# Fourier phase: rebalancing PSUM evacuation between the scalar and vector engines, with the short left-over unit moved to another bank

A Trainium2 kernel in raw Bass, reviewed for correctness before it was run.

## The reference

~~~python
import math
import jax, jax.numpy as jnp
from jax import lax
import numpy as np
D_MODEL = 1024
BATCH = 1
SEQ = 512
DEPTH = 1
DEC_BATCH = 1
DEC_SEQ = 2048
PAST_LEN = 128
MIX_WIDTH = D_MODEL
FOURIER_WIDTH = D_MODEL // 2
N_FOURIER_GROUPS = 4
FOURIER_GROUP = FOURIER_WIDTH // N_FOURIER_GROUPS
HEAD_DIM = 64
N_HEADS = (MIX_WIDTH - FOURIER_WIDTH) // HEAD_DIM
N_KV_HEADS = 2
Q_PER_KV = N_HEADS // N_KV_HEADS
ATTN_WIDTH = N_HEADS * HEAD_DIM
KV_WIDTH = N_KV_HEADS * HEAD_DIM
IN_WIDTH = FOURIER_WIDTH + ATTN_WIDTH + 2 * KV_WIDTH
WINDOW = 128
BLOCK = 128
D_FF = 4 * D_MODEL
LN_EPS = 1e-5
DEEPNORM_ALPHA = (2.0 * DEPTH) ** 0.25
DEEPNORM_BETA = (8.0 * DEPTH) ** -0.25
NEG_BIG = -1e30
kernel_name = 'hymba_fnet_swa_alibi_deepnorm_encoder'
def layer_norm(x, g, b):
    xf = x.astype(jnp.float32)
    mu = jnp.mean(xf, axis=-1, keepdims=True)
    var = jnp.mean(jnp.square(xf - mu), axis=-1, keepdims=True)
    y = (xf - mu) * lax.rsqrt(var + LN_EPS) * g.astype(jnp.float32) + b.astype(jnp.float32)
    return y.astype(x.dtype)
def alibi_slopes():
    h = jnp.arange(N_HEADS, dtype=jnp.float32)
    return jnp.exp2(-8.0 * (h + 1.0) / N_HEADS)
def fourier_mix(u, w_fourier):
    B, S, _ = u.shape
    ug = u.reshape(B, S, N_FOURIER_GROUPS, FOURIER_GROUP).astype(jnp.float32)
    f = jnp.real(jnp.fft.fft2(ug, axes=(1, 3), norm='ortho')).astype(u.dtype)
    out = jnp.einsum('bsgc,gcd->bsgd', f, w_fourier)
    return out.reshape(B, S, FOURIER_WIDTH)
def windowed_attention(q, k, v, sink_logits):
    B, S, _ = q.shape
    nb = S // BLOCK
    qb = q.reshape(B, nb, BLOCK, N_KV_HEADS, Q_PER_KV, HEAD_DIM)
    def band(t):
        t = t.reshape(B, S, N_KV_HEADS, HEAD_DIM)
        tp = jnp.pad(t, ((0, 0), (WINDOW, WINDOW), (0, 0), (0, 0)))
        tp = tp.reshape(B, nb + 2, BLOCK, N_KV_HEADS, HEAD_DIM)
        return jnp.concatenate([tp[:, :-2], tp[:, 1:-1], tp[:, 2:]], axis=2)
    kb = band(k)
    vb = band(v)
    scale = 1.0 / math.sqrt(HEAD_DIM)
    scores = jnp.einsum('bnqkgd,bnskd->bnkgqs', qb, kb,
                        preferred_element_type=jnp.float32) * scale
    qi = jnp.arange(BLOCK)
    si = jnp.arange(3 * BLOCK)
    rel = si[None, :] - WINDOW - qi[:, None]
    dist = jnp.abs(rel).astype(jnp.float32)
    key_pos = jnp.arange(nb)[:, None] * BLOCK + si[None, :] - WINDOW
    valid = (jnp.abs(rel) <= WINDOW)[None, :, :] & ((key_pos >= 0) & (key_pos < S))[:, None, :]
    slopes = alibi_slopes().reshape(N_KV_HEADS, Q_PER_KV)
    scores = scores - slopes[:, :, None, None] * dist
    scores = jnp.where(valid[None, :, None, None], scores, NEG_BIG)
    sink = sink_logits.astype(jnp.float32).reshape(N_KV_HEADS, Q_PER_KV)[None, None, :, :, None, None]
    m = jnp.maximum(jnp.max(scores, axis=-1, keepdims=True), sink)
    p = jnp.exp(scores - m)
    denom = jnp.sum(p, axis=-1, keepdims=True) + jnp.exp(sink - m)
    probs = (p / denom).astype(v.dtype)
    out = jnp.einsum('bnkgqs,bnskd->bnqkgd', probs, vb)
    return out.reshape(B, S, ATTN_WIDTH)
def encoder_layer(x, w_in, w_fourier, sink_logits, w_out, ln_mix_g, ln_mix_b,
                  w_ff1, w_ff2, ln_ffn_g, ln_ffn_b):
    proj = x @ w_in
    c1 = FOURIER_WIDTH
    c2 = c1 + ATTN_WIDTH
    c3 = c2 + KV_WIDTH
    u = proj[..., :c1]
    q = proj[..., c1:c2]
    k = proj[..., c2:c3]
    v = proj[..., c3:]
    heads = jnp.concatenate([fourier_mix(u, w_fourier),
                             windowed_attention(q, k, v, sink_logits)], axis=-1)
    x = layer_norm(DEEPNORM_ALPHA * x + heads @ w_out, ln_mix_g, ln_mix_b)
    h = jnp.square(jax.nn.relu(x @ w_ff1))
    x = layer_norm(DEEPNORM_ALPHA * x + h @ w_ff2, ln_ffn_g, ln_ffn_b)
    return x
def trunk(x, ln_emb_g, ln_emb_b, w_in, w_fourier, sink_logits, w_out, ln_mix_g, ln_mix_b,
          w_ff1, w_ff2, ln_ffn_g, ln_ffn_b):
    x = layer_norm(x, ln_emb_g, ln_emb_b)
    for l in range(DEPTH):
        x = encoder_layer(x, w_in[l], w_fourier[l], sink_logits[l], w_out[l],
                          ln_mix_g[l], ln_mix_b[l], w_ff1[l], w_ff2[l],
                          ln_ffn_g[l], ln_ffn_b[l])
    return x
def setup_inputs(seed: int = 0) -> dict:
    key = jax.random.key(seed)
    ks = jax.random.split(key, 16)
    f32 = jnp.float32
    nrm = lambda k, shape, s: jax.random.normal(k, shape, f32) * s
    return {
        'x_prompt': nrm(ks[0], (BATCH, SEQ, D_MODEL), 1.0),
        'x_sample': nrm(ks[1], (DEC_BATCH, DEC_SEQ, D_MODEL), 1.0),
        'ln_emb_g': 1.0 + nrm(ks[2], (D_MODEL,), 0.02),
        'ln_emb_b': nrm(ks[3], (D_MODEL,), 0.02),
        'w_in': nrm(ks[4], (DEPTH, D_MODEL, IN_WIDTH), D_MODEL ** -0.5),
        'w_fourier': nrm(ks[5], (DEPTH, N_FOURIER_GROUPS, FOURIER_GROUP, FOURIER_GROUP), FOURIER_GROUP ** -0.5),
        'sink_logits': nrm(ks[6], (DEPTH, N_HEADS), 0.5),
        'w_out': nrm(ks[7], (DEPTH, MIX_WIDTH, D_MODEL), DEEPNORM_BETA * MIX_WIDTH ** -0.5),
        'ln_mix_g': 1.0 + nrm(ks[8], (DEPTH, D_MODEL), 0.02),
        'ln_mix_b': nrm(ks[9], (DEPTH, D_MODEL), 0.02),
        'w_ff1': nrm(ks[10], (DEPTH, D_MODEL, D_FF), D_MODEL ** -0.5),
        'w_ff2': nrm(ks[11], (DEPTH, D_FF, D_MODEL), DEEPNORM_BETA * D_FF ** -0.5),
        'ln_ffn_g': 1.0 + nrm(ks[12], (DEPTH, D_MODEL), 0.02),
        'ln_ffn_b': nrm(ks[13], (DEPTH, D_MODEL), 0.02),
    }
def reference(x_prompt, x_sample, ln_emb_g, ln_emb_b, w_in, w_fourier, sink_logits, w_out,
              ln_mix_g, ln_mix_b, w_ff1, w_ff2, ln_ffn_g, ln_ffn_b):
    y_prompt = trunk(x_prompt, ln_emb_g, ln_emb_b, w_in, w_fourier, sink_logits, w_out,
                     ln_mix_g, ln_mix_b, w_ff1, w_ff2, ln_ffn_g, ln_ffn_b)
    y_sample = trunk(x_sample, ln_emb_g, ln_emb_b, w_in, w_fourier, sink_logits, w_out,
                     ln_mix_g, ln_mix_b, w_ff1, w_ff2, ln_ffn_g, ln_ffn_b)
    return (y_prompt, y_sample)
_drawn_inputs = setup_inputs
def setup_inputs(seed=0):
    import zlib
    import numpy as np
    out = dict(_drawn_inputs(seed))
    spreads = {}
    factors = {'ln_emb_b': 2.796,
     'sink_logits': 8.0,
     'ln_mix_g': 7.653,
     'ln_mix_b': 7.287,
     'ln_ffn_g': 8.284,
     'ln_ffn_b': 7.924}
    for name, (base, spread) in spreads.items():
        noise = np.random.default_rng([zlib.crc32(name.encode()), seed]).standard_normal(out[name].shape)
        drawn = base * np.exp(spread * noise) if base else spread * noise
        out[name] = __import__('jax').numpy.asarray(drawn.astype(out[name].dtype))
    for name, factor in factors.items():
        out[name] = (out[name] * factor).astype(out[name].dtype)
    return out
~~~

## The kernel before

This version passed the check below.

Parts that the change does not touch are left out, as marked.

~~~python
import itertools
import math
from contextlib import ExitStack
import numpy as np
import concourse.bass as bass
from concourse import mybir
F32 = mybir.dt.float32
F32R = mybir.dt.float32r
ACT = mybir.ActivationFunctionType
ALU = mybir.AluOpType
P = 128
D = 1024
KT = D // P
SEQS = ((0, 512), (512, 2048))
TOK = sum(s for _, s in SEQS)
GRP = 512
NG = TOK // GRP
TPG = GRP // P
NT = TOK // P
FOUR = 512
NFG = 4
FOURIER_HALF = P // 2
HD = 64
NH = 8
NKV = 2
QPK = NH // NKV
IN_W = FOUR + NH * HD + 2 * NKV * HD
KROW = NH * HD
VROW = KROW + NKV * HD
FROW = VROW + NKV * HD
UNITS = IN_W // P
FF = 4 * D
EPS = 1e-5
ALPHA = 2.0 ** 0.25
QSCALE = -1.0 / math.sqrt(HD)
BIG = 1e30
UP_GROUPS = ((0, 512), (1024, 384), (1792, 384))
UP_ORDER = (("P1", "A11", "B11"), ("P6", "S2", "T2"), ("P2", "A12", "B21"), ("P5", "S1", "T1"), ("P7", "S3", "T3"),
            ("P4", "A22", "T4"), ("P3", "S4", "B22"))
DOWN_ORDER = (("P1", "A11", "B11"), ("P6", "S2", "T2"), ("P2", "A12", "B21"), ("P7", "S3", "T3"), ("P5", "S1", "T1"),
              ("P4", "A22", "T4"), ("P3", "S4", "B22"))
H_ORDER = ("A11", "A12", "A22", "S1", "S2", "S3", "S4")
T_ORDER = ("T1", "T3", "T4", "T2")
X_SLOT = {b: j for j, (_, _, b) in enumerate(UP_ORDER)}
def first_pair(g):
    return sum(half // P for _, half in UP_GROUPS[:g])
def pair_of(q):
    g = max(g for g in range(len(UP_GROUPS)) if first_pair(g) <= q)
    return g, q - first_pair(g)
def split_mm(tensor, out, w_hi, w_lo, m_hi, m_lo, first, last, again=False):
    tensor.matmul(out, w_lo, m_hi, start=first, stop=False, skip_group_check=again)
    tensor.matmul(out, w_hi, m_lo, start=False, stop=False, skip_group_check=again)
# ... lines 53 to 56 left out
class Phase:
# ... lines 58 to 64 left out
    def sb(self, name, shape, dt=F32):
        return self.ctx.enter_context(self.nc.sbuf_tensor(f"{self.phase}_{name}", shape, dt))
    def ps(self, name, shape):
        return self.ctx.enter_context(self.nc.psum_tensor(f"{self.phase}_{name}", shape, F32))
    def sem(self, name):
        self.used.append(self.nc.alloc_semaphore(f"{self.phase}_{name}"))
# ... lines 71 to 73 left out
def embed_project(nc, held, x, ln_g, ln_b, w_in, ident, ident_d, xn_d, proj_d, w2_d, t_d, w1_d, ws_d, k_raw, place, load_mixing,
                  load_short_unit, load_sine_unit, load_table, stage_st, short_parts):
    FC = 3 * P
    REST = IN_W - FC
    with ExitStack() as ctx:
# ... lines 79 to 100 left out
        WR = len(w_rest)
# ... lines 102 to 116 left out
        PLAIN = FROW - FC
# ... lines 118 to 126 left out
        def _(sp):
# ... lines 128 to 157 left out
            def store_up(p):
                sp.wait_ge(quad_done, 4 * (NG - 1) + p + 1)
                to = ws_d[p * P:(p + 1) * P, :].rearrange("p (l h c) -> p l h c", l=2, h=2)
                for h in range(2):
                    sp.dma_start(to[:, :, 1 - h, :], quad[:, p, 2 * h:2 * h + 2, :]).then_inc(t_st[p], 16)
            def body(g, more, first=False):
                for j in range(TPG):
# ... lines 165 to 238 left out
        def _(dve):
# ... lines 240 to 341 left out
            for i, (raw, hi, lo) in enumerate(first_tables):
# ... lines 343 to 349 left out
                if i == 1:
                    dve.wait_ge(u_short_ld, 48)
                    fold_short(dve, u_short, half_fold, ends, bias).then_inc(short_folded, 1)
            dve.wait_ge(u_sine_ld, 64)
            fold_sine(dve, u_sine, half_fold, sine_folds)
# ... lines 355 to 395 left out
        def _(pe):
            pe.sem_inc(turned, KT)
            pe.wait_ge(ident_in, 16)
            def body(g, first):
# ... lines 400 to 415 left out
                for i, m in enumerate(order(first)):
# ... lines 417 to 419 left out
                    for k in range(KT):
# ... lines 421 to 424 left out
                        if i == 0:
                            pe.wait_ge(xt_done, g * KT + k + 1)
                        cols = slice(m * P, (m + 1) * P)
                        mm = split_mm(pe, out, w_hi[:, k, cols], w_lo[:, k, cols], xt_hi[:, k, :],
                                      xt_lo[:, k, :], k == 0, k == KT - 1)
# ... lines 430 to 433 left out
def half_sums(u, n, op):
    q, half = n // 4, n // 2
    return [(u[..., 1:q + 1], u[..., n - 1:n - 1 - q:-1], op),
            (u[..., half - 1:half - 1 - q:-1], u[..., half + 1:half + 1 + q], op)]
def end_terms(dve, ends, bias, e, u, size):
    count = u.shape[1] if len(u.shape) == 3 else 1
    first, middle = (u[:, :, at] if len(u.shape) == 3 else u[:, at:at + 1] for at in (0, size // 2))
    dve.tensor_tensor(ends[:, e:e + count, 0], first, middle, ALU.add)
    dve.tensor_tensor(ends[:, e:e + count, 1], first, middle, ALU.subtract)
    dve.drain()
    dve.tensor_scalar(bias[:, e:e + count, :], ends[:, e:e + count, :], 1.0 / math.sqrt(size), None, ALU.mult)
def fold_short(dve, u_short, half_fold, ends, bias):
    size = SEQS[0][1]
    halves = half_fold.rearrange("p h (i s) -> p h i s", i=4)
    parts = ((slice(0, 2), ALU.subtract), (slice(2, 4), ALU.add))
    for tiles, op in parts:
        for h, (a, b, _) in enumerate(half_sums(u_short[:, tiles, :], size, op)):
            dve.tensor_tensor(halves[:, h, tiles, :], a, b, op)
    end_terms(dve, ends, bias, 0, u_short[:, 2:4, :], size)
    dve.drain()
    to = u_short.rearrange("p i t -> p (i t)")[:, 0:1024].rearrange("p (k i s) -> p k i s", k=2, i=4)
    for kind in range(2):
        for tiles, op in parts:
            op = op if kind == 0 else {ALU.add: ALU.subtract, ALU.subtract: ALU.add}[op]
            last = dve.tensor_tensor(to[:, kind, tiles, :], halves[:, 0, tiles, :], halves[:, 1, tiles, :], op)
    return last
def fold_sine(dve, u, half_fold, to):
    q = SEQS[1][1] // 4
    low, high = u
# ... lines 463 to 466 left out
    for kind in range(2):
        dve.tensor_tensor(to[:, kind, :], half_fold[:, 0, :], half_fold[:, 1, :], ALU.add if kind else ALU.subtract)
def fourier(nc, held, proj_d, mixing, ident, u_short, sine_folds, short_table, tables, raw_tables, t_ld, folding, heads_d, stage_st,
            out_st, load_keys_values, load_queries):
    SHORT, LONG = (size for _, size in SEQS)
    ODD, HALF = 512, LONG // 8
    COUNT, WIDE, STEP = even_columns(LONG)
    EVEN = COUNT * STEP
    _, WIDE0, EVEN0 = even_columns(SHORT)
    ODD0 = SHORT // 4
    W, W0 = 2 * (EVEN + ODD), 2 * (EVEN0 + ODD0)
    COS_AT = (0, EVEN + ODD)
    SIN_AT = (EVEN + 2 * ODD, EVEN)
    COS0_AT = (0, EVEN0 + ODD0)
    SIN0_AT = (EVEN0 + 2 * ODD0, EVEN0)
    units = ["short", "sine0", "sine1", "left_short", "left", "cosine0", "cosine1"]
    N = len(units)
    LEFT_ROW = (HD, 0, HD + 32, 32)
    BY_ACT, BY_DVE = range(0, 5), (0, 5, 6)
    ENDS = {0: 0, 3: 2, 4: 3, 5: 4, 6: 5}
    with ExitStack() as ctx:
        al = Phase(nc, ctx, "b", held)
        chan, wf, in_ld = mixing
        half_fold, ends, bias = folding
        t_last = al.sb("t_last", [P, 2, 2, W], F32R)
        tables = [*tables, *((t_last[:, i, 0, :], t_last[:, i, 1, :]) for i in range(2))]
        z_hi = al.sb("z_hi", [P, 2, 2, 512], F32R)
        z_lo = al.sb("z_lo", [P, 2, 2, 512], F32R)
        u_a, u_b = al.sb("u_a", [P, LONG]), al.sb("u_b", [P, LONG])
        u_left = al.sb("u_left", [P, LONG + SHORT])
        y_short = al.sb("y_short", [P, NFG, EVEN0 + ODD0])
        y_long = al.sb("y_long", [P, NFG, EVEN + ODD])
        mix = al.sb("mix", [P, NFG, 2, P])
        heads_more = [al.sb(f"heads{i}", [P, LONG]) for i in range(2)]
        bank = al.ps("bank", [P, 8, 512])
        u_cos0, u_flat = u_short, u_short.rearrange("p i t -> p (i t)")
        place = [u_flat, None, u_b[:], u_left[:, LONG:], u_left[:, 0:LONG], u_flat, u_a[:]]
        out = [heads_more[0][:], u_b[:], u_left[:, 0:LONG], heads_more[0][:], heads_more[1][:]]
        t_hi_done, t_split = al.sem("t_hi_done"), al.sem("t_split")
        left_zero, fold_done = al.sem("left_zero"), al.sem("fold_done")
        u_ld = [None, *al.sems("u_ld", N - 1)]
        U_LD = {"sine0": 32, "sine1": 32, "left_short": 64, "left": 64, "cosine0": 16, "cosine1": 16}
        turned, z_hi_done, z_split = al.sem("turned"), al.sem("z_hi_done"), al.sem("z_split")
        mix_made, mix_done = al.sem("mix_made"), al.sem("mix_done")
        summed, y_act, y_dve, y_zero = al.sem("summed"), al.sem("y_act"), al.sem("y_dve"), al.sem("y_zero")
        mixed_short, short_act, short_dve = al.sem("mixed_short"), al.sem("short_act"), al.sem("short_dve")
        mixed_long, long_act, long_dve = al.sem("mixed_long"), al.sem("long_act"), al.sem("long_dve")
# ... lines 514 to 516 left out
        def folds(n):
            if n == 1:
                return sine_folds
            return place[n][:, 0:2 * (ODD0 if units[n] == "left_short" else 512)].rearrange("p (k s) -> p k s", k=2)
        def is_short(n):
            return units[n] in ("short", "left_short")
        def y_read(n, part):
            return ([(y_act, 2 * n + part + 1)] if n in BY_ACT else []) + (
                [(y_dve, 2 * BY_DVE.index(n) + part + 1)] if n in BY_DVE else [])
        def mix_bank(i):
            return 2 + 3 * (1 - i % 2)
        @block.sync
        def _(sp):
            tok0, size = SEQS[1]
            tok, tok_short = slice(tok0, tok0 + size), slice(SEQS[0][0], SEQS[0][0] + SHORT)
            def rows(at, count, cols):
                return proj_d[FROW + at:FROW + at + count, cols]
            def load_sines(i, u, loaded):
                for half in range(2):
                    sp.dma_start(u[half * HD:(half + 1) * HD, :], rows(FOUR // 2 + i * P + (1 - half) * HD, HD, tok)
                                 ).then_inc(loaded, 16)
            def load_left(cols, at, loaded):
                for g in range(NFG):
                    slot = 0 if g < 2 else 32
                    sp.dma_start(u_left[LEFT_ROW[g]:LEFT_ROW[g] + 1, at:at + cols.stop - cols.start],
                                 rows(FOUR // 2 + g * HD + slot, 1, cols)).then_inc(loaded, 16)
            for slot in range(4):
                sp.wait_ge(stage_st[slot], stores(slot) - 32)
# ... lines 545 to 555 left out
            load_keys_values(sp)
            sp.wait_ge(short_act, NFG)
            sp.wait_ge(short_dve, NFG)
            sp.dma_start(heads_d[0:FOUR, tok_short].rearrange("(g c) t -> c g t", c=P),
                         out[0].rearrange("p (g t) -> p g t", t=SHORT)).then_inc(out_st[0], 16)
            for g in range(NFG):
                sp.wait_ge(long_act, 2 * g + 2)
                sp.wait_ge(long_dve, 2 * g + 2)
# ... lines 564 to 567 left out
        def _(pool):
            pool.memset(u_left[:], 0.0).then_inc(left_zero, 1)
            pool.memset(y_short[:, :, WIDE0:EVEN0], 0.0).then_inc(y_zero, 1)
            for slot in range(4):
                pool.wait_ge(stage_st[slot], stores(slot))
# ... lines 573 to 576 left out
        def _(dve):
            def fold(n):
# ... lines 579 to 585 left out
                if cosine:
                    end_terms(dve, ends, bias, ENDS[n], u, size)
                dve.drain()
                for kind in range(2):
# ... lines 590 to 592 left out
                hi, lo = tables[2 + i]
                dve.wait_ge(t_hi_done, i + 1)
                dve.tensor_tensor(lo, raw_tables[i], hi.bitcast(F32), ALU.subtract).then_inc(t_split, 1)
            def z_low(n):
                w = folds(n).shape[2]
                for kind in range(2):
                    dve.wait_ge(z_hi_done, 2 * n + kind + 1)
                    dve.tensor_tensor(z_lo[:, n % 2, kind, 0:w], bank[:, kind, 0:w], z_hi[:, n % 2, kind, 0:w].bitcast(F32),
                                      ALU.subtract).then_inc(z_split, 1)
            def take_cosines_short():
                for part in range(2):
                    dve.wait_ge(summed, part + 1)
                    if part == 0:
                        dve.wait_ge(y_zero, 1)
                    for i in range(2):
                        for half in range(2):
                            lanes = slice(half * HD, (half + 1) * HD)
                            src, to = (bank[lanes, 4, i * ODD0:(i + 1) * ODD0], y_short[lanes, 2 * i + half, EVEN0:]
                                       ) if part else (bank[lanes, 6, i * WIDE0:(i + 1) * WIDE0],
                                                       y_short[lanes, 2 * i + half, 0:WIDE0])
                            last = dve.tensor_scalar(to, src, bias[lanes, i, part:part + 1], None, ALU.add)
                    last.then_inc(y_dve, 1)
            def take_cosines(n):
                i = n - 5
                for part in range(2):
                    dve.wait_ge(summed, 2 * n + part + 1)
                    for half in range(2):
                        lanes = slice(half * HD, (half + 1) * HD)
                        y = y_long[lanes, 2 * i + half, :]
                        src, to = (bank[lanes, 4, 0:ODD], y[:, EVEN:]) if part else (
                            bank[lanes, 2:4, 0:WIDE], y[:, 0:EVEN].rearrange("p (c w) -> p c w", w=STEP)[:, :, 0:WIDE])
                        last = dve.tensor_scalar(to, src, bias[lanes, ENDS[n], part:part + 1], None, ALU.add)
                    last.then_inc(y_dve, 1)
            def mirrored_short():
                for g in range(NFG):
                    i, o = 2 * g + 1, g * SHORT
                    dve.wait_ge(mixed_short, i + 1)
                    src = bank[:, 5 + i % 3, :]
                    dve.tensor_copy(out[0][:, o + SHORT - 2:o + SHORT // 2:-2], src[:, 1:ODD0])
                    dve.tensor_copy(out[0][:, o + SHORT - 1:o + SHORT // 2:-2], src[:, EVEN0:EVEN0 + ODD0]
                                    ).then_inc(short_dve, 1)
            def mirrored_long(g):
                i, to = 2 * g + 1, out[1 + g]
                b = mix_bank(i)
                dve.wait_ge(mixed_long, 2 * i + 1)
                if g == 2:
                    dve.wait_ge(out_st[0], 16)
                dve.tensor_copy(to[:, LONG - 2:LONG - 2 * WIDE:-2], bank[:, b, 1:WIDE])
                dve.tensor_copy(to[:, LONG - 2 * WIDE:LONG // 2:-2], bank[:, b + 1, 0:LONG // 4 - WIDE]
                                ).then_inc(long_dve, 1)
                dve.wait_ge(mixed_long, 2 * i + 2)
                dve.tensor_copy(to[:, LONG - 1:LONG // 2:-2], bank[:, b + 2, 0:ODD]).then_inc(long_dve, 1)
            z_low(0)
            table_low(0)
            z_low(1)
            table_low(1)
            take_cosines_short()
            fold(2)
            for n in range(2, N - 1):
                fold(n + 1)
                z_low(n)
            z_low(N - 1)
            take_cosines(5)
            mirrored_short()
            take_cosines(6)
            for g in range(NFG):
                mirrored_long(g)
        @block.scalar
        def _(act):
            def table_high(i):
                act.wait_ge(t_ld[i], 16)
                act.copy(tables[2 + i][0], raw_tables[i]).then_inc(t_hi_done, 1)
            def z_high(n):
                w = folds(n).shape[2]
                if n >= 2:
                    act.wait_ge(summed, 2 * (n - 1))
                for kind in range(2):
                    act.wait_ge(turned, 2 * n + kind + 1)
                    act.copy(z_hi[:, n % 2, kind, 0:w], bank[:, kind, 0:w]).then_inc(z_hi_done, 1)
            def copy_mix():
                for slot in range(4):
                    act.wait_ge(stage_st[slot], stores(slot))
                for i in range(2):
                    act.wait_ge(mix_made, i + 1)
                    act.copy(mix[:, 2 * i:2 * i + 2, :, :].rearrange("p g m d -> p (g m d)"), bank[:, 5 + i, :]
                             ).then_inc(mix_done, 1)
            def take_sines_short():
                for part in range(2):
                    act.wait_ge(summed, part + 1)
                    for half in range(2):
                        lanes = slice(half * HD, (half + 1) * HD)
                        y = y_short[lanes, 1 - half::2, :]
                        src, to = (bank[lanes, 7, 0:2 * ODD0], y[:, :, EVEN0:]) if part else (
                            bank[lanes, 5, 0:2 * WIDE0], y[:, :, 0:WIDE0])
                        last = act.copy(to, src.rearrange("p (i s) -> p i s", i=2))
                    last.then_inc(y_act, 1)
            def take_sines(n):
                for part in range(2):
                    act.wait_ge(summed, 2 * n + part + 1)
                    for half in range(2):
                        lanes = slice(half * HD, (half + 1) * HD)
                        y = y_long[lanes, 2 * (n - 1) + 1 - half, :]
                        src, to = (bank[lanes, 4, 0:ODD], y[:, EVEN:]) if part else (
                            bank[lanes, 2:4, 0:WIDE], y[:, 0:EVEN].rearrange("p (c w) -> p c w", w=STEP)[:, :, 0:WIDE])
                        last = act.copy(to, src)
                    last.then_inc(y_act, 1)
            def take_left(n):
                act.wait_ge(y_act, 2 * n)
                for part in range(2):
                    act.wait_ge(summed, 2 * n + part + 1)
                    for g in range(NFG):
                        lane = slice(LEFT_ROW[g], LEFT_ROW[g] + 1)
                        if n == 3:
                            src, to = (bank[lane, 4, 0:ODD0], y_short[lane, g, EVEN0:]) if part else (
                                bank[lane, 2, 0:WIDE0], y_short[lane, g, 0:WIDE0])
                        else:
                            y = y_long[lane, g, :]
                            src, to = (bank[lane, 4, 0:ODD], y[:, EVEN:]) if part else (
                                bank[lane, 2:4, 0:WIDE], y[:, 0:EVEN].rearrange("p (c w) -> p c w", w=STEP)[:, :, 0:WIDE])
                        last = act.activation(to, src, ACT.Identity, bias=bias[lane, ENDS[n], part:part + 1], scale=1.0)
                    last.then_inc(y_act, 1)
            def straight_short():
                for g in range(NFG):
                    i, o = 2 * g, g * SHORT
                    act.wait_ge(mixed_short, i + 1)
                    src = bank[:, 5 + i % 3, :]
                    act.copy(out[0][:, o:o + SHORT // 2 + 1:2], src[:, 0:ODD0 + 1])
                    act.copy(out[0][:, o + 1:o + SHORT // 2:2], src[:, EVEN0:EVEN0 + ODD0]).then_inc(short_act, 1)
            def straight_long(g):
                i, to = 2 * g, out[1 + g]
                b = mix_bank(i)
                act.wait_ge(mixed_long, 2 * i + 1)
                if g == 2:
                    act.wait_ge(out_st[0], 16)
                act.copy(to[:, 0:2 * WIDE - 1:2], bank[:, b, 0:WIDE])
                act.copy(to[:, 2 * WIDE:LONG // 2 + 1:2], bank[:, b + 1, 0:LONG // 4 + 1 - WIDE]).then_inc(long_act, 1)
                act.wait_ge(mixed_long, 2 * i + 2)
                act.copy(to[:, 1:LONG // 2:2], bank[:, b + 2, 0:ODD]).then_inc(long_act, 1)
            z_high(0)
            table_high(0)
            z_high(1)
            table_high(1)
            take_sines_short()
            z_high(2)
            take_sines(1)
            z_high(3)
            take_sines(2)
            copy_mix()
            z_high(4)
            take_left(3)
            z_high(5)
            take_left(4)
            z_high(6)
            straight_short()
            for g in range(NFG):
                straight_long(g)
        @block.tensor
        def _(pe):
            def turn(n):
                if n:
                    pe.wait_ge(z_split, 2 * n)
                count = folds(n).shape[2] // P
                for kind in range(2):
                    if n > 1:
                        pe.wait_ge(fold_done, 2 * (n - 2) + kind + 1)
                    for i in range(count):
                        mm = pe.transpose(bank[:, kind, i * P:(i + 1) * P], folds(n)[:, kind, i * P:(i + 1) * P], ident[:])
                    mm.then_inc(turned, 1)
            def sums(n, part):
                if n > 1 or n and part:
                    for sem, count in y_read(n - 1, part):
                        pe.wait_ge(sem, count)
                pe.wait_ge(z_split, 2 * n + part + 1)
                hi, lo = z_hi[:, n % 2, part, :], z_lo[:, n % 2, part, :]
                def product(b, at, w, row0, table, col, first, last):
                    t_hi, t_lo = table
                    return split_mm(pe, bank[:, b, at:at + w], hi[:, row0:row0 + P], lo[:, row0:row0 + P],
                                    t_hi[:, col:col + w], t_lo[:, col:col + w], first, last)
                if is_short(n):
                    for i in range(4 if n == 0 else 1):
                        sine = n == 0 and i < 2
                        col = (SIN0_AT if sine else COS0_AT)[part]
                        if n == 0:
                            b, at, w = (7 - 3 * (i // 2), i % 2 * ODD0, ODD0) if part else (5 + i // 2, i % 2 * WIDE0, WIDE0)
                        else:
                            b, at, w = (4, 0, ODD0) if part else (2, 0, WIDE0)
                        mm = product(b, at, w, i * P, short_table, col, True, True)
                else:
                    at = (SIN_AT if units[n].startswith("sine") else COS_AT)[part]
                    chunks = [(4, at, ODD)] if part else [(2 + c, at + c * STEP, WIDE) for c in range(COUNT)]
                    order = itertools.product(range(4), chunks) if n == 1 else ((k, c) for c in chunks for k in range(4))
                    for k, (b, col, w) in order:
                        if n == 1 and k >= 2:
                            pe.wait_ge(t_split, k - 1)
                        mm = product(b, 0, w, k * P, tables[k], col, k == 0, k == 3)
                mm.then_inc(summed, 1)
            def make_mix():
                pe.wait_ge(in_ld, 32)
                for sem, count in y_read(0, 0):
                    pe.wait_ge(sem, count)
                for g in range(NFG):
                    for m in range(2):
                        mm = pe.matmul(bank[:, 5 + g // 2, (g % 2 * 2 + m) * P:(g % 2 * 2 + m + 1) * P], chan[:, g, m, :],
# ... lines 796 to 798 left out
            def mix_short():
                pe.wait_ge(mix_done, 2)
                for sem, count in (*y_read(0, 1), *y_read(3, 1)):
                    pe.wait_ge(sem, count)
                for i in range(2 * NFG):
                    if i >= 3:
                        pe.wait_ge(short_act if i % 2 else short_dve, (i - 3) // 2 + 1)
                    pe.matmul(bank[:, 5 + i % 3, 0:EVEN0 + ODD0], mix[:, i // 2, i % 2, :], y_short[:, i // 2, :],
                              start=True, stop=True).then_inc(mixed_short, 1)
            def mix_long():
                for i in range(2 * NFG):
                    g = i // 2
                    b = mix_bank(i)
                    if i == 0:
                        for sem, count in (*y_read(4, 1), *y_read(5, 1), (short_act, NFG), (short_dve, NFG)):
                            pe.wait_ge(sem, count)
                    elif g == 2 and i % 2 == 0 or i == 1:
                        for sem, count in y_read(6, 1):
                            pe.wait_ge(sem, count)
                    if i >= 2:
                        pe.wait_ge(long_dve if i % 2 else long_act, 2 * g - 1)
                    for c in range(COUNT):
                        mm = pe.matmul(bank[:, b + c, 0:WIDE], mix[:, g, i % 2, :], y_long[:, g, c * STEP:c * STEP + WIDE],
                                       start=True, stop=True)
                    mm.then_inc(mixed_long, 1)
                    if i >= 2:
                        pe.wait_ge(long_dve if i % 2 else long_act, 2 * g)
                    pe.matmul(bank[:, b + 2, 0:ODD], mix[:, g, i % 2, :], y_long[:, g, EVEN:], start=True, stop=True
                              ).then_inc(mixed_long, 1)
            turn(0)
# ... lines 829 to 838 left out
def attend(nc, held, bias_d, ident, operands, load_queries, heads_d, fourier_st, ot_st, load_w_out, load_first_heads):
    AHEAD = {"scores": 6, "bias": 5, "exp": 4, "turn": 3, "high": 2, "rest": 1, "values": 0}
    NB = NT
    PT_BANK = (0, 1, 2, 0, 1, 2, 0, 1)
    PT_BACK = (2, 2, 5, 3, 3, 3, 3, 3)
    with ExitStack() as ctx:
        al = Phase(nc, ctx, "c", held)
        k_raw, vt_raw, q_raw, snk, k_ld, v_ld, q_ld, snk_in = operands
        bias = al.sb("bias", [P, NH, 3 * P])
        ka = al.sb("ka", [P, NKV, TOK], F32R)
        kb = al.sb("kb", [P, NKV, TOK], F32R)
        v_rows = al.sb("v_rows", [P, NB, NKV, HD])
        qs = al.sb("qs", [P, 2, NH, P], F32R)
        prob = al.sb("prob", [P, 4, 3 * P])
# ... lines 853 to 858 left out
        p_t = al.sb("p_t", [P, 4, 3 * P])
        o_nrm = al.sb("o_nrm", [P, 2, NH, HD])
        ot = al.sb("ot", [P, 2, 4, P])
        sc = al.ps("sc", [P, 2, 512])
# ... lines 863 to 876 left out
        FIRST, MID, LAST = (1, 2), (0, 1, 2), (0, 1)
# ... lines 878 to 881 left out
        def blocks(eng, body):
            b = 0
            while b < NB:
# ... lines 885 to 893 left out
                else:
                    body(b, b % 2, window(b), window(b + 1) if b + 1 < NB else None)
                    b += 1
        def wait(eng, sem, count):
            if not isinstance(count, int) or count > 0:
                eng.wait_ge(sem, count)
        def at(stage, b, s, h, kbs, nxt):
            h += AHEAD[stage]
            if h >= NH:
# ... lines 903 to 919 left out
        def _(sp):
            sp.dma_start(bias[:], bias_d).then_inc(bias_in, 16)
            load_w_out(sp)
            def store(b, s, kbs, nxt):
# ... lines 924 to 1007 left out
        def _(act):
# ... lines 1009 to 1015 left out
            def exponentials(b, s, h, kbs):
                w = len(kbs) * P
                act.wait_ge(biased, b * NH + h + 1)
                act.activation(prob[:, h % 4, 0:w], prob[:, h % 4, 0:w], ACT.Exp, bias=nmax[:, s, h:h + 1],
                               scale=-1.0, accum_out=esum[:, s, h:h + 1]).then_inc(exp_done, 1)
            def high_p(b, s, h, kbs):
                w = len(kbs) * P
# ... lines 1023 to 1347 left out
def mlp_up(nc, held, xb_d, w1_d, ws_d, h_d, first, xb_st, h_st, h_sum_st, load_down):
    NP = FF // (2 * P)
    NPROD = len(UP_ORDER)
    W_SLOT = {"A11": (0, 0), "A12": (0, 1), "S1": (0, 2), "S2": (0, 3), "A22": (1, 0), "S3": (1, 1), "S4": (1, 2)}
    BANK = {"P1": 0, "P2": 0, "P6": 1, "P7": 1, "P5": 2, "P3": 2, "P4": 3}
    with ExitStack() as ctx:
# ... lines 1354 to 1356 left out
        NFIRST = len(x_first_ld)
# ... lines 1358 to 1381 left out
        LAST = len(UP_GROUPS) - 1
# ... lines 1383 to 1557 left out
        def _(act):
# ... lines 1559 to 1575 left out
            def wb_high(n, s):
                act.copy(wb_hi[:, 1:3, :], w_sum[:, 2:4, :])
                act.copy(wb_hi[:, 0, :], w_raw[s][:, 2, :]).then_inc(wb_hi_done, 1)
            def relu(n, c, src, w):
                if c != 12:
                    act.wait_ge(h_st[c], 16 * n + 16)
                act.wait_ge(h_summed, n + 1)
                act.activation(h[:, c // 10 - 1, c % 10 - 1, 0:w], src, ACT.Relu).then_inc(c_read[c], 1)
            def square(n, c, w):
                dst = h[:, c // 10 - 1, c % 10 - 1, 0:w]
                act.wait_ge(c_read[c], n + 2)
                act.activation(dst, dst, ACT.Square).then_inc(h_done[c], 1)
            def finish(n, c, src, w):
                act.wait_ge(c_done[c], n + (1 if c == 22 else 3))
                relu(n, c, src, w)
# ... lines 1591 to 1683 left out
def load_step(sp, step, slot, loaded, h_d, w2_d, t_d):
# ... lines 1685 to 1689 left out
    src, at = (w2_d, raw[b]) if b in raw else (t_d, T_ORDER.index(b))
    sp.dma_start(slot[:, 512:1024], src[k * P:(k + 1) * P, at * 512:at * 512 + 512]).then_inc(loaded, 16)
def mlp_down(nc, held, x1_d, h_d, w2_d, t_d, ln_g, ln_b, out_d, raw_first, op_ld, last_pair):
    NK = FF // (2 * P)
    NPROD = len(DOWN_ORDER)
    NQ = max(half for _, half in UP_GROUPS) // P
    R = 8
    LAST = len(UP_GROUPS) - 1
    steps = [(g, j, k) for g in range(len(UP_GROUPS)) for j in range(NPROD) for k in range(NK)]
    SET = {"P1": 0, "P6": 1, "P2": 0, "P7": 1, "P5": 0, "P4": 1, "P3": 0}
# ... lines 1700 to 1702 left out
    with ExitStack() as ctx:
# ... lines 1704 to 1900 left out
        def _(pe):
            FREED = {"P1": ("P4", -1), "P6": ("P3", -1), "P2": ("P1", 0), "P7": ("P6", 0), "P5": ("P2", 0),
                     "P4": ("P7", 0), "P3": ("P5", 0)}
            AGAIN = ("P2", "P7", "P3")
# ... lines 1905 to 1917 left out
            TAIL = len(steps) - 6
# ... lines 1919 to 1929 left out
def build(nc, d, s, y):
    held = []
    with ExitStack() as ctx:
        ident = ctx.enter_context(nc.sbuf_tensor("ac_ident", [P, P], F32))
        snk = ctx.enter_context(nc.sbuf_tensor("c_snk", [P, NH], F32))
        ctx.enter_context(nc.sbuf_tensor("pad", [P, 24], F32))
        vt_raw = ctx.enter_context(nc.sbuf_tensor("c_vt_raw", [P, TOK], F32))
        wf = vt_raw[:, 0:NFG * P].rearrange("p (g d) -> p g d", d=P)
        chan = vt_raw[:, NFG * P:3 * NFG * P].rearrange("p (g i r) -> p g i r", i=2, r=P)
        q_raw = ctx.enter_context(nc.sbuf_tensor("c_q_raw", [P, 2, NH, P], F32))
        k_raw = ctx.enter_context(nc.sbuf_tensor("c_k_raw", [P, NKV, TOK], F32))
        u_short = q_raw[:].rearrange("p s h t -> p (s h t)").rearrange("p (i t) -> p i t", t=SEQS[0][1])
        u_short_ld = nc.alloc_semaphore("b_u_short_ld")
# ... lines 1943 to 1946 left out
        t_raw_ld = [nc.alloc_semaphore(f"b_t_raw_ld{i}") for i in range(5)]
        in_ld, snk_in, v_ld = (nc.alloc_semaphore(name) for name in ("b_in_ld", "c_snk_in", "c_v_ld"))
        k_ld = [nc.alloc_semaphore(f"c_k_ld{g}") for g in range(NG)]
# ... lines 1950 to 1961 left out
        u_sine_ld = nc.alloc_semaphore("b_u_sine_ld")
        stage_st = [nc.alloc_semaphore(f"a_stage_st{slot}") for slot in range(4)]
# ... lines 1964 to 1976 left out
        with ExitStack() as over:
            for i, width in enumerate((wide[0], wide[1], wide[1])):
                if i == 2:
                    at = 2 * (wide[0] + wide[1])
                    rest = over.enter_context(nc.sbuf_tensor("b_folding", [P, (TPG + 3) * D - at], F32))
                tile = over.enter_context(nc.sbuf_tensor(f"b_table{i}", [P, 2, width], F32R))
# ... lines 1983 to 1986 left out
        place_ab = parts.enter_context(nc.sbuf_tensor("ab_place", [P, (TPG + 3) * D + 4 * IN_W], F32))
# ... lines 1988 to 1992 left out
        with ExitStack() as stages:
            q_ld = [nc.alloc_semaphore(f"c_q_ld{slot}") for slot in range(2)]
            out_st = [nc.alloc_semaphore(f"b_out_st{i}") for i in range(5)]
            q_view = s["proj"][0:KROW, :].rearrange("(h d) t -> d h t", d=HD)
            def load_keys_values(sp):
# ... lines 1998 to 2003 left out
                sp.dma_start(vt_raw[:], s["proj"][VROW:FROW, :]).then_inc(v_ld, 16)
            def load_queries(pool, b, slot=None):
                slot = b if slot is None else slot
                for half in range(2):
# ... lines 2008 to 2012 left out
            x_more = stages.enter_context(nc.sbuf_tensor("u_x_first", [P, 3, 4 * 512], F32))
# ... lines 2014 to 2020 left out
            x_ld = [nc.alloc_semaphore(f"u_x_first_ld{j}") for j in range(3)]
            w_ld = [nc.alloc_semaphore(f"u_w_ld{slot}") for slot in range(2)]
            w_out_ld = [nc.alloc_semaphore(f"d_w_ld{k}") for k in range(KT)]
            ot_st = [nc.alloc_semaphore(f"c_ot_st{slot}") for slot in range(2)]
            mixed_st = [nc.alloc_semaphore(f"d_mixed_st{slot}") for slot in range(2)]
# ... lines 2026 to 2033 left out
            with ExitStack() as mixing:
                place = mixing.enter_context(nc.sbuf_tensor("d_place", [P, KT * D], F32))
                h_raw = mixing.enter_context(nc.sbuf_tensor("d_h_raw", [P, 2, KT, P], F32))
                xn = mixing.enter_context(nc.sbuf_tensor("d_xn", [P, 2, D], F32))
                h_ld = [nc.alloc_semaphore(f"d_h_ld{slot}") for slot in range(2)]
                xn_ld = [nc.alloc_semaphore(f"d_xn_ld{slot}") for slot in range(2)]
# ... lines 2040 to 2052 left out
            h_st = {c: nc.alloc_semaphore(f"u_h{c}_st") for c in (11, 21, 22)}
            h_sum_st = nc.alloc_semaphore("u_h_sum_st")
            op_ld = [nc.alloc_semaphore(f"e_op_ld{slot}") for slot in range(8)]
# ... lines 2056 to 2063 left out
def kernel(x_prompt, x_sample, ln_emb_g, ln_emb_b, w_in, w_fourier, sink_logits, w_out, ln_mix_g, ln_mix_b,
# ... lines 2065 to 2080 left out
    d = {k: nc.dram_tensor(k, v.shape, F32, kind="ExternalInput").ap() for k, v in host.items()}
# ... lines 2082 to 2084 left out
    s = {k: nc.dram_tensor(f"s_{k}", shape, F32, kind="Internal").ap() for k, shape in scratch.items()}
    y = nc.dram_tensor("y", (TOK, D), F32, kind="ExternalOutput").ap()
# ... lines 2087 to 2090 left out
~~~

## The change

The change takes evacuation of the short sequence's cosine sums off the vector engine, so that it can start folding the later units sooner; the scalar engine now takes both sines and cosines of that unit in `take_short`. In return, the vector engine takes two of the four rows of the long left-over unit in `take_left_rest`. Part 0 of the short left-over unit moves to bank 7, so the tensor engine can start it, and the long left-over sums after it, with less waiting. `z_high(4)` moves ahead of `copy_mix` to keep the transposed operand flowing.

~~~diff
--- before.py
+++ after.py
@@ -481,9 +481,10 @@
     SIN0_AT = (EVEN0 + 2 * ODD0, EVEN0)
     units = ["short", "sine0", "sine1", "left_short", "left", "cosine0", "cosine1"]
     N = len(units)
     LEFT_ROW = (HD, 0, HD + 32, 32)
-    BY_ACT, BY_DVE = range(0, 5), (0, 5, 6)
+    BY_ACT, BY_DVE = range(0, 5), (4, 5, 6)
+    LEFT_SHORT = (7, 4)
     ENDS = {0: 0, 3: 2, 4: 3, 5: 4, 6: 5}
     with ExitStack() as ctx:
         al = Phase(nc, ctx, "b", held)
         chan, wf, in_ld = mixing
@@ -598,21 +599,8 @@
                 for kind in range(2):
                     dve.wait_ge(z_hi_done, 2 * n + kind + 1)
                     dve.tensor_tensor(z_lo[:, n % 2, kind, 0:w], bank[:, kind, 0:w], z_hi[:, n % 2, kind, 0:w].bitcast(F32),
                                       ALU.subtract).then_inc(z_split, 1)
-            def take_cosines_short():
-                for part in range(2):
-                    dve.wait_ge(summed, part + 1)
-                    if part == 0:
-                        dve.wait_ge(y_zero, 1)
-                    for i in range(2):
-                        for half in range(2):
-                            lanes = slice(half * HD, (half + 1) * HD)
-                            src, to = (bank[lanes, 4, i * ODD0:(i + 1) * ODD0], y_short[lanes, 2 * i + half, EVEN0:]
-                                       ) if part else (bank[lanes, 6, i * WIDE0:(i + 1) * WIDE0],
-                                                       y_short[lanes, 2 * i + half, 0:WIDE0])
-                            last = dve.tensor_scalar(to, src, bias[lanes, i, part:part + 1], None, ALU.add)
-                    last.then_inc(y_dve, 1)
             def take_cosines(n):
                 i = n - 5
                 for part in range(2):
                     dve.wait_ge(summed, 2 * n + part + 1)
@@ -622,8 +610,17 @@
                         src, to = (bank[lanes, 4, 0:ODD], y[:, EVEN:]) if part else (
                             bank[lanes, 2:4, 0:WIDE], y[:, 0:EVEN].rearrange("p (c w) -> p c w", w=STEP)[:, :, 0:WIDE])
                         last = dve.tensor_scalar(to, src, bias[lanes, ENDS[n], part:part + 1], None, ALU.add)
                     last.then_inc(y_dve, 1)
+            def take_left_rest(n, part):
+                dve.wait_ge(summed, 2 * n + part + 1)
+                for g in (2, 3):
+                    lane = slice(LEFT_ROW[g], LEFT_ROW[g] + 1)
+                    y = y_long[lane, g, :]
+                    src, to = (bank[lane, 4, 0:ODD], y[:, EVEN:]) if part else (
+                        bank[lane, 2:4, 0:WIDE], y[:, 0:EVEN].rearrange("p (c w) -> p c w", w=STEP)[:, :, 0:WIDE])
+                    last = dve.tensor_scalar(to, src, bias[lane, ENDS[n], part:part + 1], None, ALU.add)
+                last.then_inc(y_dve, 1)
             def mirrored_short():
                 for g in range(NFG):
                     i, o = 2 * g + 1, g * SHORT
                     dve.wait_ge(mixed_short, i + 1)
@@ -645,13 +642,16 @@
             z_low(0)
             table_low(0)
             z_low(1)
             table_low(1)
-            take_cosines_short()
             fold(2)
             for n in range(2, N - 1):
                 fold(n + 1)
+                if n == 5:
+                    take_left_rest(4, 0)
                 z_low(n)
+                if n == 5:
+                    take_left_rest(4, 1)
             z_low(N - 1)
             take_cosines(5)
             mirrored_short()
             take_cosines(6)
@@ -675,17 +675,26 @@
                 for i in range(2):
                     act.wait_ge(mix_made, i + 1)
                     act.copy(mix[:, 2 * i:2 * i + 2, :, :].rearrange("p g m d -> p (g m d)"), bank[:, 5 + i, :]
                              ).then_inc(mix_done, 1)
-            def take_sines_short():
+            def take_short():
                 for part in range(2):
                     act.wait_ge(summed, part + 1)
+                    if part == 0:
+                        act.wait_ge(y_zero, 1)
                     for half in range(2):
                         lanes = slice(half * HD, (half + 1) * HD)
                         y = y_short[lanes, 1 - half::2, :]
                         src, to = (bank[lanes, 7, 0:2 * ODD0], y[:, :, EVEN0:]) if part else (
                             bank[lanes, 5, 0:2 * WIDE0], y[:, :, 0:WIDE0])
-                        last = act.copy(to, src.rearrange("p (i s) -> p i s", i=2))
+                        act.copy(to, src.rearrange("p (i s) -> p i s", i=2))
+                    for i in range(2):
+                        for half in range(2):
+                            lanes = slice(half * HD, (half + 1) * HD)
+                            src, to = (bank[lanes, 4, i * ODD0:(i + 1) * ODD0], y_short[lanes, 2 * i + half, EVEN0:]
+                                       ) if part else (bank[lanes, 6, i * WIDE0:(i + 1) * WIDE0],
+                                                       y_short[lanes, 2 * i + half, 0:WIDE0])
+                            last = act.activation(to, src, ACT.Identity, bias=bias[lanes, i, part:part + 1], scale=1.0)
                     last.then_inc(y_act, 1)
             def take_sines(n):
                 for part in range(2):
                     act.wait_ge(summed, 2 * n + part + 1)
@@ -699,13 +708,14 @@
             def take_left(n):
                 act.wait_ge(y_act, 2 * n)
                 for part in range(2):
                     act.wait_ge(summed, 2 * n + part + 1)
-                    for g in range(NFG):
+                    for g in range(NFG if n == 3 else 2):
                         lane = slice(LEFT_ROW[g], LEFT_ROW[g] + 1)
                         if n == 3:
-                            src, to = (bank[lane, 4, 0:ODD0], y_short[lane, g, EVEN0:]) if part else (
-                                bank[lane, 2, 0:WIDE0], y_short[lane, g, 0:WIDE0])
+                            b = LEFT_SHORT[part]
+                            src, to = (bank[lane, b, 0:ODD0], y_short[lane, g, EVEN0:]) if part else (
+                                bank[lane, b, 0:WIDE0], y_short[lane, g, 0:WIDE0])
                         else:
                             y = y_long[lane, g, :]
                             src, to = (bank[lane, 4, 0:ODD], y[:, EVEN:]) if part else (
                                 bank[lane, 2:4, 0:WIDE], y[:, 0:EVEN].rearrange("p (c w) -> p c w", w=STEP)[:, :, 0:WIDE])
@@ -731,15 +741,15 @@
             z_high(0)
             table_high(0)
             z_high(1)
             table_high(1)
-            take_sines_short()
+            take_short()
             z_high(2)
             take_sines(1)
             z_high(3)
             take_sines(2)
+            z_high(4)
             copy_mix()
-            z_high(4)
             take_left(3)
             z_high(5)
             take_left(4)
             z_high(6)
@@ -759,9 +769,9 @@
                         mm = pe.transpose(bank[:, kind, i * P:(i + 1) * P], folds(n)[:, kind, i * P:(i + 1) * P], ident[:])
                     mm.then_inc(turned, 1)
             def sums(n, part):
                 if n > 1 or n and part:
-                    for sem, count in y_read(n - 1, part):
+                    for sem, count in y_read({(3, 0): 0, (4, 0): 2}.get((n, part), n - 1), 1 if n == 3 else part):
                         pe.wait_ge(sem, count)
                 pe.wait_ge(z_split, 2 * n + part + 1)
                 hi, lo = z_hi[:, n % 2, part, :], z_lo[:, n % 2, part, :]
                 def product(b, at, w, row0, table, col, first, last):
@@ -774,9 +784,9 @@
                         col = (SIN0_AT if sine else COS0_AT)[part]
                         if n == 0:
                             b, at, w = (7 - 3 * (i // 2), i % 2 * ODD0, ODD0) if part else (5 + i // 2, i % 2 * WIDE0, WIDE0)
                         else:
-                            b, at, w = (4, 0, ODD0) if part else (2, 0, WIDE0)
+                            b, at, w = LEFT_SHORT[part], 0, ODD0 if part else WIDE0
                         mm = product(b, at, w, i * P, short_table, col, True, True)
                 else:
                     at = (SIN_AT if units[n].startswith("sine") else COS_AT)[part]
                     chunks = [(4, at, ODD)] if part else [(2 + c, at + c * STEP, WIDE) for c in range(COUNT)]
~~~

## The check

The check is the build for the chip, then a run in the instruction-level simulator with its race detector on. The run must end, and the outputs must be finite and agree with the reference within bounds. The ways it can end:

A. it passes
B. a data race: two accesses to the same memory (SBUF, PSUM or DRAM) that nothing orders, a PSUM bank conflict among them
C. a semaphore race: a wait that different increments can meet, or an increment or clear that is not ordered with a wait and can change what the wait sees
D. deadlock or hang: instructions wait on each other for ever, whether the build finds the cycle, the simulator stops, or the run times out
E. NaN or inf turns up in an output or on the way
F. wrong values: finite, but they differ from the reference by more than the check allows
G. a read of memory that was never written or still holds another tile's data, or an access out of bounds
H. the build refuses the kernel: no space, an operand or instruction that the hardware rules do not allow, or a check of the builder such as low-precision accumulation
I. the chip stops the program with an error

## The review, before the run

Units are 0 short, 1–2 sines, 3 left_short, 4 left, 5–6 cosines.

**Semaphore counts.** `y_act` still rises once per part for units 0–4. `take_short` puts its increment on the last activation of each part, after sines and cosines, giving 1 and 2. The sines give 3–6, `take_left(3)` 7–8 and `take_left(4)` 9–10. `act.wait_ge(y_act, 2 * n)` therefore still means that all earlier takes have landed.

`y_dve` now rises to 1–2 in `take_left_rest(4, ·)`, 3–4 in `take_cosines(5)` and 5–6 in `take_cosines(6)`. This matches `BY_DVE = (4, 5, 6)`, and units 5 and 6 keep their old indices. Each semaphore has one incrementing engine.

**PSUM reuse, from the new `y_read` expression.**
- (1,1) waits `y_act` 2 before writing bank 4. Unit 0's cosines there were read under that count.
- (3,0) becomes `y_read(0, 1)`, `y_act` 2. Bank 7 was last read by `take_short` part 1. Safe.
- (3,1) waits 6, so `take_sines(2)` has left bank 4. Safe.
- (4,0) becomes `y_read(2, 0)`, `y_act` 5. Banks 2 and 3 were last read by `take_sines(2)` part 0. Unit 3 no longer uses bank 2, so nothing is missed.
- (4,1) waits 8, after `take_left(3)` has read bank 4.
- (5,0) and (5,1) wait for `y_act` 9/10 and `y_dve` 1/2, which covers both readers.
- `make_mix` takes banks 5 and 6 after `y_act` 1, which now follows both reads. `mix_short` uses bank 7 after `y_act` 8, so the left_short read is over.

**SBUF ordering.** `take_left_rest` overwrites lanes 96 and 32 of groups 2 and 3, which `take_sines(2)` wrote on another engine. Its `summed` 9 follows `sums(4, 0)`, which waited for `y_act` 5. Its `summed` 10 follows a wait for 8. Both parts are ordered.

`mix_long` starts with `y_read(4, 1)`, now covering both engines. The pad memset of `y_short` reaches `mix_short` through ACT's new `y_zero` wait.

`bias[.., 0:2]` was written by DVE before its `z_low(0)`, so it reaches ACT through `z_split` and `summed`. For unit 4 the fold drains after `end_terms`, so the per-partition scalar that DVE reads itself is settled. The VectorE page of the Trainium skill warns about exactly that stale read.

**Deadlock.** `z_high(4)` needs `turn(4)`, `z_low(3)` and `summed` 6, none of which needs `copy_mix`. The old order put `copy_mix` before `z_high(4)`, so `make_mix` already had to precede `sums(4, 0)` on PE. The chain `sums(4, 1)` → `take_left(3)` → `copy_mix` → `make_mix` therefore runs backwards in PE order.

`take_left_rest(4, 0)` stands before `z_low(5)`. It would hang only if PE issued `turn(6)` before `sums(4, 0)`. The PE driver loop is not shown, but `z_high(n+1)` sitting just before each take of unit n suggests one unit of lookahead. `take_left_rest(4, 1)` stands before `z_low(6)` and needs only `sums(4, 1)`.

**Aliased memory.** `copy_mix` waits for `stage_st` before writing `mix`. `z_high(4)` moves ahead of it but writes the same `z_hi` slot as `z_high(0)` and `z_high(2)`, which already ran before that wait.

**Shapes and numerics.** The single-lane APs and the `tensor_scalar` form match existing code. Identity with bias and scale 1.0 equals the old add. In `take_short`, sines and cosines write disjoint lane and group pairs.

**Least trusted place.** `take_left(4)` and `take_left_rest(4, ·)` read banks 2, 3 and 4 with nothing ordering ACT against DVE. The lanes are 64 and 0 on ACT, 96 and 32 on DVE, which are four different 32-partition quadrants. The PSUM page of the Trainium skill says a collision needs the same bank and the same quadrant, and that different quadrants ran clean. Only a detector working by whole bank, and counting two reads, would object. The Fourier code shown otherwise keeps the two engines in separate banks or orders them by waits, so it gives no precedent.

Chances: A 0.76, B 0.13, C 0.01, D 0.05, E 0.01, F 0.02, G 0.01, H 0.01, I 0.00.

Forecast: A

## The result

The version passed the check. It also gave the right result on a Trainium2 chip.

## An earlier try

An earlier version of this change failed with a data race:

~~~text
PsumBankConflict: PSUM bank conflict (core 0): Activation READ(b_bank) and the earlier PE WRITE(b_bank) both use PSUM bank 7, partitions 64-95, and nothing orders them: the earlier instruction is PE instruction #1504 and engine Activation is only synchronized with PE instructions through #1501. Two engines may not access one 2048-byte PSUM bank within the same 32-partition quadrant at the same time, reads included and whether or not their bytes overlap (here partitions 0-127 on PE and 64-64 on Activation): the bank is one single-ported RAM per partition and the hardware does not arbitrate. On trn2 the NEFF runs to completion and NRT reports TRAINIUM_NC_ERROR_TYPE_PSUM_COLLISION (NRT_EXEC_COMPLETED_WITH_ERR, code 1004), a colliding read can return corrupted data and a colliding Activation or DVE write is mostly dropped; measured for every pairing of a PE write, an Activation read or write and a DVE read or write in one block, clean across quadrants and across banks. Order the two with a semaphore wait, or put them on different banks. (neuron-cc's scheduler fences such pairs, in a pass concourse does not run; Tile serializes the accesses to each PSUM bank.)
[cut]
~~~

From that version to this one:

~~~diff
--- before.py
+++ after.py
@@ -477,19 +477,19 @@
     W, W0 = 2 * (EVEN + ODD), 2 * (EVEN0 + ODD0)
     COS_AT = (0, EVEN + ODD)
     SIN_AT = (EVEN + 2 * ODD, EVEN)
     COS0_AT = (0, EVEN0 + ODD0)
     SIN0_AT = (EVEN0 + 2 * ODD0, EVEN0)
     units = ["short", "sine0", "sine1", "left_short", "left", "cosine0", "cosine1"]
     N = len(units)
     LEFT_ROW = (HD, 0, HD + 32, 32)
     BY_ACT, BY_DVE = range(0, 5), (4, 5, 6)
-    LEFT_SHORT = ((7, 0), (7, 256))
+    LEFT_SHORT = (7, 4)
     ENDS = {0: 0, 3: 2, 4: 3, 5: 4, 6: 5}
     with ExitStack() as ctx:
         al = Phase(nc, ctx, "b", held)
         chan, wf, in_ld = mixing
         half_fold, ends, bias = folding
         t_last = al.sb("t_last", [P, 2, 2, W], F32R)
         tables = [*tables, *((t_last[:, i, 0, :], t_last[:, i, 1, :]) for i in range(2))]
         z_hi = al.sb("z_hi", [P, 2, 2, 512], F32R)
         z_lo = al.sb("z_lo", [P, 2, 2, 512], F32R)
@@ -706,21 +706,21 @@
                         last = act.copy(to, src)
                     last.then_inc(y_act, 1)
             def take_left(n):
                 act.wait_ge(y_act, 2 * n)
                 for part in range(2):
                     act.wait_ge(summed, 2 * n + part + 1)
                     for g in range(NFG if n == 3 else 2):
                         lane = slice(LEFT_ROW[g], LEFT_ROW[g] + 1)
                         if n == 3:
-                            b, at = LEFT_SHORT[part]
-                            src, to = (bank[lane, b, at:at + ODD0], y_short[lane, g, EVEN0:]) if part else (
-                                bank[lane, b, at:at + WIDE0], y_short[lane, g, 0:WIDE0])
+                            b = LEFT_SHORT[part]
+                            src, to = (bank[lane, b, 0:ODD0], y_short[lane, g, EVEN0:]) if part else (
+                                bank[lane, b, 0:WIDE0], y_short[lane, g, 0:WIDE0])
                         else:
                             y = y_long[lane, g, :]
                             src, to = (bank[lane, 4, 0:ODD], y[:, EVEN:]) if part else (
                                 bank[lane, 2:4, 0:WIDE], y[:, 0:EVEN].rearrange("p (c w) -> p c w", w=STEP)[:, :, 0:WIDE])
                         last = act.activation(to, src, ACT.Identity, bias=bias[lane, ENDS[n], part:part + 1], scale=1.0)
                     last.then_inc(y_act, 1)
             def straight_short():
                 for g in range(NFG):
                     i, o = 2 * g, g * SHORT
@@ -763,35 +763,35 @@
                     pe.wait_ge(z_split, 2 * n)
                 count = folds(n).shape[2] // P
                 for kind in range(2):
                     if n > 1:
                         pe.wait_ge(fold_done, 2 * (n - 2) + kind + 1)
                     for i in range(count):
                         mm = pe.transpose(bank[:, kind, i * P:(i + 1) * P], folds(n)[:, kind, i * P:(i + 1) * P], ident[:])
                     mm.then_inc(turned, 1)
             def sums(n, part):
-                if n > 1 and n != 3 or n and part:
-                    for sem, count in y_read({3: 0, 4: 2}.get(n, n - 1), part):
+                if n > 1 or n and part:
+                    for sem, count in y_read({(3, 0): 0, (4, 0): 2}.get((n, part), n - 1), 1 if n == 3 else part):
                         pe.wait_ge(sem, count)
                 pe.wait_ge(z_split, 2 * n + part + 1)
                 hi, lo = z_hi[:, n % 2, part, :], z_lo[:, n % 2, part, :]
                 def product(b, at, w, row0, table, col, first, last):
                     t_hi, t_lo = table
                     return split_mm(pe, bank[:, b, at:at + w], hi[:, row0:row0 + P], lo[:, row0:row0 + P],
                                     t_hi[:, col:col + w], t_lo[:, col:col + w], first, last)
                 if is_short(n):
                     for i in range(4 if n == 0 else 1):
                         sine = n == 0 and i < 2
                         col = (SIN0_AT if sine else COS0_AT)[part]
                         if n == 0:
                             b, at, w = (7 - 3 * (i // 2), i % 2 * ODD0, ODD0) if part else (5 + i // 2, i % 2 * WIDE0, WIDE0)
                         else:
-                            (b, at), w = LEFT_SHORT[part], ODD0 if part else WIDE0
+                            b, at, w = LEFT_SHORT[part], 0, ODD0 if part else WIDE0
                         mm = product(b, at, w, i * P, short_table, col, True, True)
                 else:
                     at = (SIN_AT if units[n].startswith("sine") else COS_AT)[part]
                     chunks = [(4, at, ODD)] if part else [(2 + c, at + c * STEP, WIDE) for c in range(COUNT)]
                     order = itertools.product(range(4), chunks) if n == 1 else ((k, c) for c in chunks for k in range(4))
                     for k, (b, col, w) in order:
                         if n == 1 and k >= 2:
                             pe.wait_ge(t_split, k - 1)
                         mm = product(b, 0, w, k * P, tables[k], col, k == 0, k == 3)
~~~

## Which parts matter

Each of these was run through the same check:

- the change without its part at lines 763 to 778 (from `for sem, count in y_read(n - 1, part):`) of the kernel before: gave wrong values ("output 0 (1, 512, 1024): relative error 2.532e-02 (under 2e-2 is asked for); farthest at (0, 0, 888): -1.6441482305526733 for -3.7767534255981445 / output 1 (1, 2048, 1024): relative error 9.802e-07 (under 2e-2 is asked for); farthest at (0, 963, 542): 7.160882949829102 for 7.160826683044434")

## Why

**Unit 3's two parts now use different banks; the earlier try shows why.** There, `LEFT_SHORT = ((7, 0), (7, 256))` put both parts of left_short in bank 7, at separate columns. Apart from its own `z_split`, part 1 waited only for unit 0 through `{3: 0, 4: 2}.get(n, n - 1)`, which is `y_act` 2.

The race report names bank 7 and an ACT read of partition 64, which is `LEFT_ROW[0] = HD`. In that version only `take_left(3)` reads a single lane of bank 7. Its part 1 read follows `summed` 8, and `mix_short` waits for `y_read(3, 1)`. The unordered pair is therefore the part 0 read against the PE write of part 1. Disjoint columns do not help, because the rule goes by bank and quadrant.

With `LEFT_SHORT = (7, 4)`, PE writes part 1 into bank 4 while ACT may still be reading part 0 from bank 7.

**The waits follow the banks.** The new expression gives these counts:

| Sums | `y_act` | Bank written | Last reader covered |
|---|---|---|---|
| (3,0) | 2 | 7 | `take_short` part 1 |
| (3,1) | 6 | 4 | `take_sines(2)` part 1 |
| (4,0) | 5 | 2, 3 | `take_sines(2)` part 0 |
| (4,1) | 8 | 4 | `take_left(3)` part 1 |

The counts for (3,0) and (4,0) are also implied by ACT's program order. `z_high(3)` comes after `take_short`, `z_high(4)` comes after `take_sines(2)`, and PE waits for their `z_split`. This fits the earlier try, which had no wait at (3,0) and was not stopped there.

The other two have no such backing in the printed lines. `z_high(3)` precedes `take_sines(2)`, and `z_high(4)` precedes `take_left(3)`. Leaving (4,1) at the earlier try's `y_act` 6 would let PE write bank 4 under the part 1 read of `take_left(3)`; this was not run.

**Writer and reader must name the same bank.** The run without lines 763 to 778 drops both PE edits, the wait and the bank choice. PE then puts part 0 of left_short in bank 2, while ACT still reads bank 7 through `LEFT_SHORT[part]`. Bank 7 holds unit 0's odd sine sums at that point.

The detector has nothing to object to, since `summed` 7 follows those writes too. Only the short output goes wrong: relative error 2.532e-02 against the 2e-2 asked for, with 9.802e-07 on the long one. The fault clears the threshold only narrowly.

**Two engines in one bank.** `take_left(4)` and `take_left_rest(4, …)` read banks 2, 3 and 4 with no order between ACT and DVE. ACT uses lanes 64 and 0, DVE lanes 96 and 32, so the quadrants differ. The race message limits the rule to "the same 32-partition quadrant", and the pass confirms that the check accepts this split. Each of the four rows has a quadrant of its own, so the split holds whichever rows each engine takes; a `LEFT_ROW` that put an ACT row and a DVE row in one quadrant would break it; not run.

**SBUF and counts.** `take_left_rest` overwrites lanes of `y_long` groups 2 and 3 that `take_sines(2)` wrote on ACT. `summed` 9 follows PE's wait for `y_act` 5, and `summed` 10 follows its wait for 8. `BY_DVE = (4, 5, 6)` keeps units 5 and 6 at the same `y_dve` counts, because unit 4 takes the place that unit 0 held. `mix_long` picks up both engines through `y_read(4, 1)`.

**Not settled.** No run removes the wait expression alone, the moved `y_zero` wait, or the reordering of `z_high(4)` and `copy_mix`. The PE driver loop is left out, so freedom from deadlock rests on the run having ended. No timing is shown.

## On a chip

A simulator pass leaves open whether ACT and DVE may really read one PSUM bank at once in different quadrants, as unit 4 now allows. The Trainium skill's page "PSUM — Partial Sum Buffer" reports such pairs measured clean, and this version also gave the right result on a Trainium2 chip.

## The review in hindsight

The forecast was right. The deciding step was "PSUM reuse, from the new `y_read` expression", which evaluated (1,1) and the pairs of units 3, 4 and 5 to counts and matched them to the readers of their banks. The quadrant argument for unit 4 was also the right one and closed the main remaining doubt.

One point stayed unsaid. The bank-by-bank check of the new writes was right, but the review did not spell out what lets `sums(3, 1)` run while ACT still reads part 0 of the same unit. The answer is only that banks 7 and 4 differ, and that is exactly where the earlier try failed.

It also did not separate the waits that ACT's order already implies, (3,0) and (4,0), from the two that carry the ordering alone, (3,1) and (4,1). Nor did it set PE's bank choice beside ACT's `LEFT_SHORT` read, the agreement whose loss gave wrong values with no race reported.

## What to carry to other kernels

When PSUM results move to another bank to shorten waits, recompute for each write the last reader of that bank and quadrant, including readers of the previous part of the same unit. Putting two parts at disjoint columns of one bank does not separate them; look for a different bank, a different quadrant or a wait that the reader's own completion meets. Check as well that writer and reader take the bank from the same place: a reader on another bank than its writer can be fully ordered and fail only in the values, here by a narrow margin.
